# A change to a kernel

A Trainium2 kernel in Tile for eight cores. Each change is traced through the code before it is run; then its result is given, and at the end why.

## The inputs

From the reference program:

~~~python
D_MODEL = 4096
BATCH = 1
SEQ = 256
DEPTH = 1
CHUNK = 64
W_A = 4096
H_A = 16
BW_A = W_A // H_A
CONV_W = 4
LRU_C = 8.0
W_B = 4096
G_B = 16
DG_B = W_B // G_B
SPATIAL = 128
MIX = W_A + W_B
IN_COLS = 2 * W_A + 3 * W_B
EPS = 1e-6
kernel_name = "hybrid_rglru_gmlp_parallel_heads"
_drawn_inputs = setup_float32
def setup_float32(seed: int = 0) -> dict:
    key = jax.random.key(0)
    ks = jax.random.split(key, 16)
    f32 = jnp.float32
    x = jax.random.normal(ks[0], (BATCH, SEQ, D_MODEL), f32)
    norm_g = 1.0 + 0.1 * jax.random.normal(ks[1], (DEPTH, D_MODEL), f32)
    w_in = jax.random.normal(ks[2], (DEPTH, D_MODEL, IN_COLS), f32) * D_MODEL ** -0.5
    conv_w = jax.random.normal(ks[3], (DEPTH, CONV_W, W_A), f32) * CONV_W ** -0.5
    conv_b = 0.01 * jax.random.normal(ks[4], (DEPTH, W_A), f32)
    w_gate_a = jax.random.normal(ks[5], (DEPTH, H_A, BW_A, BW_A), f32) * BW_A ** -0.5
    b_gate_a = 0.01 * jax.random.normal(ks[6], (DEPTH, H_A, BW_A), f32)
    w_gate_x = jax.random.normal(ks[7], (DEPTH, H_A, BW_A, BW_A), f32) * BW_A ** -0.5
    b_gate_x = 0.01 * jax.random.normal(ks[8], (DEPTH, H_A, BW_A), f32)
    u0 = jax.random.uniform(ks[9], (DEPTH, W_A), f32, minval=0.9, maxval=0.999)
    a0 = u0 ** (1.0 / LRU_C)
    lru_lambda = jnp.log(a0) - jnp.log1p(-a0)
    ln_v_g = 1.0 + 0.1 * jax.random.normal(ks[10], (DEPTH, W_B), f32)
    ln_v_b = 0.01 * jax.random.normal(ks[11], (DEPTH, W_B), f32)
    w_spatial = 0.5 * jax.random.normal(ks[12], (DEPTH, G_B, SPATIAL, SPATIAL), f32) * SPATIAL ** -0.5
    b_spatial = 1.0 + 0.1 * jax.random.normal(ks[13], (DEPTH, G_B, SPATIAL), f32)
    w_out = jax.random.normal(ks[14], (DEPTH, MIX, D_MODEL), f32) * MIX ** -0.5
    final_g = 1.0 + 0.1 * jax.random.normal(ks[15], (D_MODEL,), f32)
    return {"x": x, "norm_g": norm_g, "w_in": w_in, "conv_w": conv_w, "conv_b": conv_b,
            "w_gate_a": w_gate_a, "b_gate_a": b_gate_a, "w_gate_x": w_gate_x, "b_gate_x": b_gate_x,
            "lru_lambda": lru_lambda, "ln_v_g": ln_v_g, "ln_v_b": ln_v_b,
            "w_spatial": w_spatial, "b_spatial": b_spatial, "w_out": w_out, "final_g": final_g}
def setup_float32(seed=0):
    import zlib
    import numpy as np
    out = dict(_drawn_inputs(seed))
    spreads = {}
    factors = {'conv_b': 3.766, 'b_gate_a': 64.0, 'b_gate_x': 64.0, 'ln_v_g': 5.115, 'ln_v_b': 58.885}
    for name, (base, spread) in spreads.items():
        noise = np.random.default_rng([zlib.crc32(name.encode()), seed]).standard_normal(out[name].shape)
        drawn = base * np.exp(spread * noise) if base else spread * noise
        out[name] = __import__('jax').numpy.asarray(drawn.astype(out[name].dtype))
    for name, factor in factors.items():
        out[name] = (out[name] * factor).astype(out[name].dtype)
    return out
def setup_inputs():
    return {k: jnp.asarray(v).astype(jnp.bfloat16) for k, v in setup_float32(0).items()}
~~~

## The kernel

This version passes the check below. Lines that stand in the diff are not repeated here, as marked.

~~~python
# ... lines 1 to 6 stand in the diff
AF = mybir.ActivationFunctionType
ALU = mybir.AluOpType
AXL = mybir.AxisListType
D = 4096
S = 256
CW = 512
NK = 32
EPS = 1e-6
def input_shard_spec():
    return {
        "conv_w": (None, None, AX),
        "conv_b": (None, AX),
        "w_gate_a": (None, AX, None, None),
        "b_gate_a": (None, AX, None),
        "w_gate_x": (None, AX, None, None),
        "b_gate_x": (None, AX, None),
        "lru_lambda": (None, AX),
        "ln_v_g": (None, AX),
        "ln_v_b": (None, AX),
        "w_spatial": (None, AX, None, None),
        "b_spatial": (None, AX, None),
        "w_out": (None, None, AX),
        "final_g": (AX,),
    }
def kernel(tc, ins, outs):
    nc = tc.nc
    out = outs[0]
    V, A, P, T, SP = nc.vector, nc.scalar, nc.gpsimd, nc.tensor, nc.sync
# ... lines 35 to 43 stand in the diff
        xp_ = es.enter_context(tc.sbuf_pool(name="xtp", bufs=2))
        tp = es.enter_context(tc.sbuf_pool(name="tp", bufs=2))
# ... lines 46 to 77 stand in the diff
                V.tensor_reduce(acc[:], sq[:].rearrange("p k t -> p t k"), axis=AXL.X, op=ALU.add)
            else:
# ... lines 80 to 213 stand in the diff
            for (z, wg_) in ((zr, wga), (zi, wgx)):
                for jt in range(2):
                    for it in range(2):
                        T.matmul(z[:, jt * S:(jt + 1) * S], lhsT=wg_[:, h, it, jt * 128:(jt + 1) * 128],
                                 rhs=xcb[:, h * 2 + it, :], start=(it == 0), stop=(it == 1))
# ... lines 219 to 329 stand in the diff
~~~

## The check

Each version is built for the chip and then run in the instruction-level simulator with its race detector on. The run must end, and the outputs must be finite and agree with the reference within bounds. A version can fail by a data race, a semaphore race, a deadlock, NaN or inf, wrong values, a read of memory that it has not written, or a refusal by the build. The simulator fills memory that was never written with NaN and refuses most reads of bytes that still belong to an earlier tile. Tile gives a tile its slot at its first write; tiles of one tag take their slots in the order in which the code first writes them, while other ready work may be reordered; a deadlock over slots is found when the kernel is built.

## Change 1, to the kernel above

~~~diff
--- before.py
+++ after.py
@@ -1,6 +1,7 @@
 import numpy as np
 import concourse.bass as bass
 from concourse import mybir
+from contextlib import ExitStack
 AX = ("core_a", "core_b", "hbm")
 BF = mybir.dt.bfloat16
 F32 = mybir.dt.float32
@@ -35,9 +36,8 @@
     ident_np = np.eye(128, dtype=np.float32)
     sel_np = np.zeros((128, 2), dtype=np.float32)
     for p in range(16):
-        sel_np[p, p % 2] = 1.0
+        sel_np[p, p % 2] = 1.0 / D
     cst = nc.inline_tensor(np.concatenate([ident_np, sel_np], axis=1), name="cst_tab")
-    from contextlib import ExitStack
     with ExitStack() as es:
         cp = es.enter_context(tc.sbuf_pool(name="cp", bufs=1))
         wp = es.enter_context(tc.sbuf_pool(name="wp", bufs=14))
@@ -46,32 +46,49 @@
         ps = es.enter_context(tc.psum_pool(name="ps", bufs=8))
         def bank(nm):
             return ps.tile([128, 512], F32, name=nm, tag="bank")
-        pid = SP.partition_id()
         x2 = ins["x"][0]
         w_in = ins["w_in"][0].rearrange("(kt p) c -> p kt c", p=128)
         w_out = ins["w_out"][0].rearrange("(kt p) c -> p kt c", p=128)
+        pid = SP.partition_id()
+        es.enter_context(tc.manual_schedule())
+        def half(t, ct):
+            return t[ct // 2][:, (ct % 2) * S:(ct % 2 + 1) * S]
+        def load_w(sec, ck, pieces=((0, 4),)):
+            t = wp.tile([128, 4, CW], BF, name=f"w{sec}_{ck}", tag="w")
+            for a, b in pieces:
+                SP.dma_start(out=t[:, a:b, :], in_=w_in[:, ck * 4 + a:ck * 4 + b, bass.ds(pid * CW + sec * D, CW)])
+            return t
+        def load_wo(ck):
+            t = wp.tile([128, 4, CW], BF, name=f"wo{ck}", tag="w")
+            SP.dma_start(out=t[:], in_=w_out[:, ck * 4:ck * 4 + 4, :])
+            return t
+        wz = cp.tile([128, 256], BF, name="wz")
+        P.memset(wz[:], 0.0)
+        ones = cp.tile([128, 128], F32, name="ones")
+        P.memset(ones[:], 1.0 / D)
+        onesb = cp.tile([1, 128], BF, name="onesb")
+        P.memset(onesb[:], 1.0)
         gT = cp.tile([128, 1, 32], BF, name="gT")
-        A.dma_start_transpose(out=gT[:], in_=ins["norm_g"][0].rearrange("(k p) -> k p", p=128))
+        SP.dma_start_transpose(out=gT[:], in_=ins["norm_g"][0].rearrange("(k p) -> k p", p=128))
+        xT = {}
+        def load_x(c, pieces=((0, 4),)):
+            t = xp_.tile([128, 4, S], BF, name=f"xT{c}", tag="xT")
+            xT[c] = t
+            for a, b in pieces:
+                SP.dma_start_transpose(out=t[:, a:b, :], in_=x2[:, c * 512 + a * 128:c * 512 + b * 128])
+        warm = bank("warm")
+        for i in range(12):
+            T.matmul(warm[:, 0:256], lhsT=wz[:, 0:128], rhs=wz[:], start=True, stop=True, skip_group_check=True)
         gTf = cp.tile([128, 32], F32, name="gTf")
-        V.tensor_copy(gTf[:], gT[:, 0, :])
-        xT = []
-        for c in range(8):
-            t = xp_.tile([128, 4, S], BF, name=f"xT{c}", tag="xT")
-            A.dma_start_transpose(out=t[:], in_=x2[:, c * 512:(c + 1) * 512])
-            xT.append(t)
-        def load_w(sec, ck):
-            t = wp.tile([128, 4, CW], BF, name=f"w{sec}_{ck}", tag="w")
-            SP.dma_start(out=t[:], in_=w_in[:, ck * 4:ck * 4 + 4, bass.ds(pid * CW + sec * D, CW)])
-            return t
         acc = cp.tile([128, S], F32, name="acc")
-        hT = []
-        for c in range(8):
-            h = cp.tile([128, 4, S], BF, name=f"hT{c}")
+        hT = {}
+        def prep_x(c):
+            h = cp.tile([128, 4, S], BF, name=f"hT{c}", tag=f"h{c}")
             for k in range(4):
                 kt = c * 4 + k
                 V.tensor_scalar(out=h[:, k, :], in0=xT[c][:, k, :], scalar1=gTf[:, kt:kt + 1],
                                 scalar2=None, op0=ALU.mult)
-            hT.append(h)
+            hT[c] = h
             sq = tp.tile([128, 4, S], F32, name=f"sq{c}", tag="big")
             A.activation(sq[:], xT[c][:], AF.Square)
             if c == 0:
@@ -80,134 +97,166 @@
                 pr = tp.tile([128, S], F32, name=f"pr{c}", tag="sm", bufs=6)
                 V.tensor_reduce(pr[:], sq[:].rearrange("p k t -> p t k"), axis=AXL.X, op=ALU.add)
                 P.tensor_tensor(out=acc[:], in0=acc[:], in1=pr[:], op=ALU.add)
+        def chan_mm(dst, w, ck, k):
+            kt = ck * 4 + k
+            for ct in range(4):
+                T.matmul(half(dst, ct), lhsT=w[:, k, ct * 128:(ct + 1) * 128], rhs=hT[ck][:, k, :],
+                         start=(kt == 0 and ct % 2 == 0), stop=(kt == NK - 1), skip_group_check=True)
         xa_ps = [bank("xa0"), bank("xa1")]
         v_ps = [bank("v0"), bank("v1")]
         ga_ps = [bank("ga0"), bank("ga1")]
-        def chan_mm(dst, w, ck, k):
-            kt = ck * 4 + k
-            for ct in range(4):
-                T.matmul(dst[ct // 2][:, (ct % 2) * S:(ct % 2 + 1) * S],
-                         lhsT=w[:, k, ct * 128:(ct + 1) * 128], rhs=hT[ck][:, k, :],
-                         start=(kt == 0 and ct % 2 == 0), stop=(kt == NK - 1), skip_group_check=True)
+        par = cp.tile([32, 128], BF, name="par")
+        ctab = cp.tile([128, 130], F32, name="ctab")
+        ident = ctab[:, 0:128]
+        identb = cp.tile([128, 128], BF, name="identb")
+        wga = cp.tile([128, 2, 2, 256], BF, name="wga")
+        wgx = cp.tile([128, 2, 2, 256], BF, name="wgx")
+        wsp = cp.tile([128, 2, 128], BF, name="wsp")
+        bsp = cp.tile([1, 256], BF, name="bsp")
+        lng = cp.tile([128, CW], BF, name="lng")
+        lnb = cp.tile([128, CW], BF, name="lnb")
+        fgb = cp.tile([128, CW], BF, name="fgb")
+        xo = cp.tile([128, 2, CW], BF, name="xo")
+        pT = cp.tile([128, 32], F32, name="pT")
+        hb = cp.tile([128, 8], F32, name="hb")
+        spl = cp.tile([128, 4], F32, name="spl")
+        cneg = cp.tile([128, 4], F32, name="cneg")
+        cpos = cp.tile([128, 4], F32, name="cpos")
+        wsT = cp.tile([128, 2, 128], BF, name="wsT")
+        rbc = cp.tile([128, S], F32, name="rbc")
+        rtok = cp.tile([128, 2], F32, name="rtok")
+        cw = lambda k, ct: pT[:, k * 4 + ct:k * 4 + ct + 1]
+        cb = lambda ct: pT[:, 16 + ct:17 + ct]
+        def small_loads(ck):
+            if ck == 2:
+                SP.dma_start(out=ctab[:], in_=cst[:, :])
+                SP.dma_start(out=par[0:16, :], in_=ins["conv_w"][0].rearrange("k (c p) -> (k c) p", p=128))
+                SP.dma_start(out=par[16:20, :], in_=ins["conv_b"][0].rearrange("(c p) -> c p", p=128))
+                SP.dma_start(out=par[20:24, :], in_=ins["lru_lambda"][0].rearrange("(c p) -> c p", p=128))
+                SP.dma_start(out=par[24:28, :], in_=ins["b_gate_a"][0].rearrange("h (c p) -> (h c) p", p=128))
+                SP.dma_start(out=par[28:32, :], in_=ins["b_gate_x"][0].rearrange("h (c p) -> (h c) p", p=128))
+            if ck == 3:
+                SP.dma_start(out=wsp[:], in_=ins["w_spatial"][0].rearrange("g i j -> i g j"))
+                SP.dma_start(out=bsp[:], in_=ins["b_spatial"][:, :, :].rearrange("a g i -> a (g i)"))
+            if ck == 4:
+                for h in range(2):
+                    SP.dma_start(out=wga[:, h], in_=ins["w_gate_a"][0, h].rearrange("(it p) j -> p it j", p=128))
+                    SP.dma_start(out=wgx[:, h], in_=ins["w_gate_x"][0, h].rearrange("(it p) j -> p it j", p=128))
+            if ck == 6:
+                SP.dma_start(out=lng[:], in_=ins["ln_v_g"][:, :].to_broadcast([128, CW]))
+                SP.dma_start(out=lnb[:], in_=ins["ln_v_b"][:, :].to_broadcast([128, CW]))
+        wq = {}
+        load_x(0, ((0, 2),))
+        wq[0, 0] = wp.tile([128, 4, CW], BF, name="w0_0", tag="w")
+        for a, b in ((0, 1), (1, 2)):
+            SP.dma_start(out=wq[0, 0][:, a:b, :], in_=w_in[:, a:b, bass.ds(pid * CW, CW)])
+        SP.dma_start_transpose(out=xT[0][:, 2:4, :], in_=x2[:, 256:512])
+        SP.dma_start(out=wq[0, 0][:, 2:4, :], in_=w_in[:, 2:4, bass.ds(pid * CW, CW)])
+        wq[3, 0] = load_w(3, 0, ((0, 2), (2, 4)))
+        wq[1, 0] = load_w(1, 0)
+        load_x(1)
+        for sec in (0, 3, 1):
+            wq[sec, 1] = load_w(sec, 1)
+        V.tensor_copy(gTf[:], gT[:, 0, :])
         for ck in range(8):
-            wx, wv, wg = load_w(0, ck), load_w(3, ck), load_w(1, ck)
+            prep_x(ck)
+            if ck + 2 < 8:
+                load_x(ck + 2)
+                for sec in (0, 3, 1):
+                    wq[sec, ck + 2] = load_w(sec, ck + 2)
+                small_loads(ck + 2)
+            wx, wv, wg = wq[0, ck], wq[3, ck], wq[1, ck]
             for k in range(4):
                 chan_mm(xa_ps, wx, ck, k)
+            if ck == 4:
+                V.tensor_copy(identb[:], ident)
+                pps = bank("pps")
+                T.matmul(pps[:, 0:32], lhsT=par[0:32, :], rhs=identb[0:32, 0:32], start=True, stop=True)
+                V.tensor_copy(pT[:], pps[:, 0:32])
+                V.tensor_scalar(out=hb[:], in0=pT[:, 24:32], scalar1=0.5, scalar2=None, op0=ALU.mult)
+                A.activation(spl[:], pT[:, 20:24], AF.Softplus, scale=-1.0)
+                V.tensor_scalar(out=cneg[:], in0=spl[:], scalar1=-4.0, scalar2=None, op0=ALU.mult)
+                V.tensor_scalar(out=cpos[:], in0=spl[:], scalar1=4.0, scalar2=None, op0=ALU.mult)
+            if ck == 5:
+                for g in range(2):
+                    wps = ps.tile([128, 128], BF, name=f"wps{g}", tag="bank")
+                    T.transpose(wps[:], wsp[:, g, :], identb[:])
+                    V.tensor_copy(wsT[:, g, :], wps[:])
+                P.memset(wsT[64:128, :, 0:64], 0.0)
             for k in range(4):
                 for b in range(2):
                     T.matmul(v_ps[b][:], lhsT=hT[ck][:, k, b * 128:(b + 1) * 128], rhs=wv[:, k, :],
                              start=(ck == 0 and k == 0), stop=(ck == 7 and k == 3))
+            if ck == 7:
+                sps = bank("sps")
+                T.matmul(sps[:, 0:256], lhsT=ones[:], rhs=acc[:], start=True, stop=True, skip_group_check=True)
+                for b in range(2):
+                    T.matmul(sps[:, 256 + b:257 + b], lhsT=acc[:, b * 128:(b + 1) * 128], rhs=ones[:, 0:1],
+                             start=False, stop=True, skip_group_check=True)
+                P.tensor_scalar(out=rtok[:], in0=sps[:, 256:258], scalar1=EPS, scalar2=-0.5, op0=ALU.add, op1=ALU.pow)
+                P.tensor_scalar(out=rbc[:], in0=sps[:, 0:256], scalar1=EPS, scalar2=-0.5, op0=ALU.add, op1=ALU.pow)
             for k in range(4):
                 chan_mm(ga_ps, wg, ck, k)
-        ctab = cp.tile([128, 130], F32, name="ctab")
-        P.dma_start(out=ctab[:], in_=cst[:, :])
-        ident = ctab[:, 0:128]
-        identb = cp.tile([128, 128], BF, name="identb")
-        P.tensor_copy(identb[:], ident)
-        ones = cp.tile([128, 128], F32, name="ones")
-        P.memset(ones[:], 1.0)
-        onesb = cp.tile([1, 128], BF, name="onesb")
-        P.memset(onesb[:], 1.0)
-        epst = cp.tile([128, 1], F32, name="epst")
-        P.memset(epst[:], EPS)
-        par = cp.tile([32, 128], BF, name="par")
-        P.dma_start(out=par[0:16, :], in_=ins["conv_w"][0].rearrange("k (c p) -> (k c) p", p=128))
-        P.dma_start(out=par[16:20, :], in_=ins["conv_b"][0].rearrange("(c p) -> c p", p=128))
-        P.dma_start(out=par[20:24, :], in_=ins["lru_lambda"][0].rearrange("(c p) -> c p", p=128))
-        P.dma_start(out=par[24:28, :], in_=ins["b_gate_a"][0].rearrange("h (c p) -> (h c) p", p=128))
-        P.dma_start(out=par[28:32, :], in_=ins["b_gate_x"][0].rearrange("h (c p) -> (h c) p", p=128))
-        wga = cp.tile([128, 2, 2, 256], BF, name="wga")
-        wgx = cp.tile([128, 2, 2, 256], BF, name="wgx")
-        for h in range(2):
-            P.dma_start(out=wga[:, h], in_=ins["w_gate_a"][0, h].rearrange("(it p) j -> p it j", p=128))
-            P.dma_start(out=wgx[:, h], in_=ins["w_gate_x"][0, h].rearrange("(it p) j -> p it j", p=128))
-        wsp = cp.tile([128, 2, 128], BF, name="wsp")
-        P.dma_start(out=wsp[:], in_=ins["w_spatial"][0].rearrange("g i j -> i g j"))
-        bsp = cp.tile([1, 256], BF, name="bsp")
-        P.dma_start(out=bsp[:], in_=ins["b_spatial"][:, :, :].rearrange("a g i -> a (g i)"))
-        lng = cp.tile([128, CW], BF, name="lng")
-        lnb = cp.tile([128, CW], BF, name="lnb")
-        fgb = cp.tile([128, CW], BF, name="fgb")
-        P.dma_start(out=lng[:], in_=ins["ln_v_g"][:, :].to_broadcast([128, CW]))
-        P.dma_start(out=lnb[:], in_=ins["ln_v_b"][:, :].to_broadcast([128, CW]))
-        P.dma_start(out=fgb[:], in_=ins["final_g"][:].rearrange("(a c) -> a c", a=1).to_broadcast([128, CW]))
-        pps = bank("pps")
-        T.matmul(pps[:, 0:32], lhsT=par[0:32, :], rhs=identb[0:32, 0:32], start=True, stop=True)
-        pT = cp.tile([128, 32], F32, name="pT")
-        V.tensor_copy(pT[:], pps[:, 0:32])
-        cw = lambda k, ct: pT[:, k * 4 + ct:k * 4 + ct + 1]
-        cb = lambda ct: pT[:, 16 + ct:17 + ct]
-        hb = cp.tile([128, 8], F32, name="hb")
-        V.tensor_scalar(out=hb[:], in0=pT[:, 24:32], scalar1=0.5, scalar2=None, op0=ALU.mult)
-        spl = cp.tile([128, 4], F32, name="spl")
-        A.activation(spl[:], pT[:, 20:24], AF.Softplus, scale=-1.0)
-        cneg = cp.tile([128, 4], F32, name="cneg")
-        cpos = cp.tile([128, 4], F32, name="cpos")
-        V.tensor_scalar(out=cneg[:], in0=spl[:], scalar1=-4.0, scalar2=None, op0=ALU.mult)
-        V.tensor_scalar(out=cpos[:], in0=spl[:], scalar1=4.0, scalar2=None, op0=ALU.mult)
-        wsT = cp.tile([128, 2, 128], BF, name="wsT")
-        for g in range(2):
-            wps = ps.tile([128, 128], BF, name=f"wps{g}", tag="bank")
-            T.transpose(wps[:], wsp[:, g, :], identb[:])
-            V.tensor_copy(wsT[:, g, :], wps[:])
-        P.memset(wsT[64:128, :, 0:64], 0.0)
-        sps = bank("sps")
-        T.matmul(sps[:, 0:256], lhsT=ones[:], rhs=acc[:], start=True, stop=True)
-        rbc = cp.tile([128, S], F32, name="rbc")
-        rsq = cp.tile([128, S], F32, name="rsq")
-        A.activation(rsq[:], sps[:, 0:256], AF.Sqrt, scale=1.0 / D, bias=epst[:])
-        V.reciprocal(rbc[:], rsq[:])
-        sps2 = bank("sps2")
-        for b in range(2):
-            T.matmul(sps2[:, b:b + 1], lhsT=acc[:, b * 128:(b + 1) * 128], rhs=ones[:, 0:1], start=True, stop=True)
-        rtk = cp.tile([128, 2], F32, name="rtk")
-        A.activation(rtk[:], sps2[:, 0:2], AF.Sqrt, scale=1.0 / D, bias=epst[:])
-        rtok = cp.tile([128, 2], F32, name="rtok")
-        V.reciprocal(rtok[:], rtk[:])
+        wu = [load_w(2, ck) for ck in range(8)]
+        SP.dma_start(out=fgb[:], in_=ins["final_g"][:].rearrange("(a c) -> a c", a=1).to_broadcast([128, CW]))
+        SP.dma_start(out=xo[:], in_=x2.rearrange("(b p) c -> p b c", p=128)[:, :, bass.ds(pid * CW, CW)])
+        wb = [load_w(4, ck) for ck in range(8)]
+        wo = [load_wo(ck) for ck in range(16)]
+        st_all = cp.tile([16, S], F32, name="st_all")
+        allA = cp.tile([128, 8, 1024], BF, name="allA")
+        allB = cp.tile([128, 8, 1024], BF, name="allB")
+        gath = [cp.tile([128, 8, 257], F32, name="gath0"),
+                cp.tile([128, 8, 129], F32, name="gath1"),
+                cp.tile([128, 8, 129], F32, name="gath2")]
+        cc = es.enter_context(tc.collective(
+            replica_groups=[list(range(8))],
+            shared_outs=[st_all[:], allA[:], allB[:]] + [g[:] for g in gath], sems=6))
         vg = cp.tile([128, 2, CW], F32, name="vg")
         vst = cp.tile([128, 2, 2], F32, name="vst")
         for b in range(2):
             A.activation(vg[:, b, :], v_ps[b][:], AF.Gelu, scale=rtok[:, b:b + 1], accum_out=vst[:, b, 0:1])
+        for b in range(2):
             vsq = tp.tile([128, CW], F32, name=f"vsq{b}", tag="big")
             A.activation(vsq[:], vg[:, b, :], AF.Square, accum_out=vst[:, b, 1:2])
-        tps = bank("tps")
-        for b in range(2):
-            T.matmul(tps[0:2, b * 128:(b + 1) * 128], lhsT=vst[:, b, :], rhs=ident, start=True, stop=True)
-        strow = cp.tile([2, S], F32, name="strow")
-        V.tensor_copy(strow[:], tps[0:2, 0:256])
-        st_all = cp.tile([16, S], F32, name="st_all")
-        allA = cp.tile([128, 8, 1024], BF, name="allA")
-        allB = cp.tile([128, 8, 1024], BF, name="allB")
-        gath = [cp.tile([128, 8, 257], F32, name=f"gath{b}") for b in range(2)]
-        cc = es.enter_context(tc.collective(
-            replica_groups=[list(range(8))],
-            shared_outs=[st_all[:], allA[:], allB[:], gath[0][:], gath[1][:]], sems=5))
-        inc = cc.remote_dma_broadcast_einops(st_all[:], strow[:], remote_sem=cc.sems[0], repeat="R k f -> S (R k) f")
-        cc.wait_inc(cc.sems[0], inc, acquire=[st_all[:]])
         xpad = cp.tile([128, 4, S + 3], F32, name="xpad")
         P.memset(xpad[:, :, 0:3], 0.0)
         xc = cp.tile([128, 4, S], F32, name="xc")
         xcb = cp.tile([128, 4, S], BF, name="xcb")
-        for ct in range(4):
-            V.tensor_tensor(out=xpad[:, ct, 3:], in0=xa_ps[ct // 2][:, (ct % 2) * S:(ct % 2 + 1) * S], in1=rbc[:], op=ALU.mult)
+        xg = cp.tile([128, 4, S], F32, name="xg", tag="xg")
+        tg = cp.tile([128, 4, S], F32, name="tg", tag="tg")
+        yg = cp.tile([128, 4, S], BF, name="yg")
+        for ct in range(4):
+            V.tensor_tensor(out=xpad[:, ct, 3:], in0=half(xa_ps, ct), in1=rbc[:], op=ALU.mult)
+        for ct in range(4):
             A.activation(xc[:, ct, :], xpad[:, ct, 3:S + 3], AF.Identity, scale=cw(3, ct), bias=cb(ct))
+        for ct in range(4):
             for k in range(3):
                 V.scalar_tensor_tensor(out=xc[:, ct, :], in0=xpad[:, ct, k:k + S], scalar=cw(k, ct), in1=xc[:, ct, :],
                                        op0=ALU.mult, op1=ALU.add)
             P.tensor_copy(xcb[:, ct, :], xc[:, ct, :])
         u_ps = [bank("u0"), bank("u1")]
-        gb_ps = [bank("gb0"), bank("gb1")]
-        for ck in range(8):
-            wu = load_w(2, ck)
-            for k in range(4):
-                chan_mm(u_ps, wu, ck, k)
+        for ck in range(2):
+            for k in range(4):
+                chan_mm(u_ps, wu[ck], ck, k)
+        tps = bank("tps")
+        for b in range(2):
+            T.matmul(tps[0:2, b * 128:(b + 1) * 128], lhsT=vst[:, b, :], rhs=ident, start=True, stop=True)
+        strow = cp.tile([2, S], F32, name="strow")
+        A.copy(strow[:], tps[0:2, 0:256])
+        inc = cc.remote_dma_broadcast_einops(st_all[:], strow[:], remote_sem=cc.sems[0], repeat="R k f -> S (R k) f")
+        cc.wait_inc(cc.sems[0], inc, acquire=[st_all[:]])
+        for ck in range(2, 4):
+            for k in range(4):
+                chan_mm(u_ps, wu[ck], ck, k)
+        for ct in range(4):
+            V.tensor_tensor(out=xg[:, ct, :], in0=half(ga_ps, ct), in1=rbc[:], op=ALU.mult)
+            A.activation(tg[:, ct, :], xg[:, ct, :], AF.Tanh, scale=0.5)
         ya = cp.tile([128, 4, S], BF, name="ya")
         ab = cp.tile([128, 4, S], F32, name="ab", tag="ab")
         th = cp.tile([128, 4, S], F32, name="th", tag="th")
         trr = cp.tile([128, 4, S], F32, name="trr", tag="trr")
         tii = cp.tile([128, 4, S], F32, name="tii", tag="tii")
-        hh = cp.tile([128, 4, S], F32, name="hh")
-        yg = cp.tile([128, 4, S], BF, name="yg")
+        hh = cp.tile([128, 4, S], F32, name="hh", tag="xg")
         for h in range(2):
             zr = bank(f"zr{h}")
             zi = bank(f"zi{h}")
@@ -219,111 +268,138 @@
             for jt in range(2):
                 ct = h * 2 + jt
                 A.activation(trr[:, ct, :], zr[:, jt * S:(jt + 1) * S], AF.Tanh, scale=0.5, bias=hb[:, ct:ct + 1])
+            for jt in range(2):
+                ct = h * 2 + jt
                 A.activation(tii[:, ct, :], zi[:, jt * S:(jt + 1) * S], AF.Tanh, scale=0.5, bias=hb[:, 4 + ct:5 + ct])
+        V.scalar_tensor_tensor(out=yg[:], in0=tg[:], scalar=1.0, in1=xg[:], op0=ALU.add, op1=ALU.mult)
         for ct in range(4):
             A.activation(ab[:, ct, :], trr[:, ct, :], AF.Exp, scale=cneg[:, ct:ct + 1], bias=cneg[:, ct:ct + 1])
             A.activation(th[:, ct, :], trr[:, ct, :], AF.Tanh, scale=cpos[:, ct:ct + 1], bias=cpos[:, ct:ct + 1])
-            xg = tp.tile([128, S], F32, name=f"xg{ct}", tag="sm", bufs=6)
-            tg = tp.tile([128, S], F32, name=f"tg{ct}", tag="sm", bufs=6)
-            V.tensor_tensor(out=xg[:], in0=ga_ps[ct // 2][:, (ct % 2) * S:(ct % 2 + 1) * S], in1=rbc[:], op=ALU.mult)
-            A.activation(tg[:], xg[:], AF.Tanh, scale=0.5)
-            V.scalar_tensor_tensor(out=yg[:, ct, :], in0=tg[:], scalar=1.0, in1=xg[:], op0=ALU.add, op1=ALU.mult)
-            V.tensor_tensor(out=trr[:, ct, :], in0=ab[:, ct, :], in1=ab[:, ct, :], op=ALU.mult)
-            V.scalar_tensor_tensor(out=th[:, ct, :], in0=trr[:, ct, :], scalar=1.0, in1=th[:, ct, :], op0=ALU.add, op1=ALU.mult)
             V.scalar_tensor_tensor(out=tii[:, ct, :], in0=tii[:, ct, :], scalar=1.0, in1=xc[:, ct, :], op0=ALU.add, op1=ALU.mult)
-        A.activation(th[:], th[:], AF.Sqrt, scale=0.25)
-        for ct in range(4):
-            V.tensor_tensor(out=tii[:, ct, :], in0=tii[:, ct, :], in1=th[:, ct, :], op=ALU.mult)
-            V.tensor_tensor_scan(out=hh[:, ct, :], data0=ab[:, ct, :], data1=tii[:, ct, :], initial=0.0, op0=ALU.mult, op1=ALU.add)
-            V.scalar_tensor_tensor(out=ya[:, ct, :], in0=yg[:, ct, :], scalar=0.5, in1=hh[:, ct, :], op0=ALU.mult, op1=ALU.mult)
+        for h in range(2):
+            r = slice(h * 2, h * 2 + 2)
+            V.tensor_tensor(out=trr[:, r, :], in0=ab[:, r, :], in1=ab[:, r, :], op=ALU.mult)
+            V.scalar_tensor_tensor(out=th[:, r, :], in0=trr[:, r, :], scalar=1.0, in1=th[:, r, :], op0=ALU.add, op1=ALU.mult)
+            P.tensor_scalar(out=th[:, r, :], in0=th[:, r, :], scalar1=0.25, scalar2=0.5, op0=ALU.mult, op1=ALU.pow)
+            V.tensor_tensor(out=tii[:, r, :], in0=tii[:, r, :], in1=th[:, r, :], op=ALU.mult)
+            for ct in range(h * 2, h * 2 + 2):
+                V.tensor_tensor_scan(out=hh[:, ct, :], data0=ab[:, ct, :], data1=tii[:, ct, :], initial=0.0, op0=ALU.mult, op1=ALU.add)
+            V.scalar_tensor_tensor(out=ya[:, r, :], in0=yg[:, r, :], scalar=0.5, in1=hh[:, r, :], op0=ALU.mult, op1=ALU.mult)
+        for ck in range(4, 8):
+            for k in range(4):
+                chan_mm(u_ps, wu[ck], ck, k)
         inc = cc.remote_dma_broadcast_einops(allA[:], ya[:].rearrange("p c t -> p (c t)"), remote_sem=cc.sems[1], repeat="R p f -> S p R f")
         cc.wait_inc(cc.sems[1], inc, acquire=[allA[:]])
+        gb_ps = [bank("gb0"), bank("gb1")]
+        gu = cp.tile([128, 4, S], BF, name="gu")
+        pp = cp.tile([128, 4, S], BF, name="pp")
+        yb = cp.tile([128, 4, S], BF, name="yb")
+        for ck in range(1):
+            for k in range(4):
+                chan_mm(gb_ps, wb[ck], ck, k)
         sts = bank("sts")
         for b in range(2):
             T.matmul(sts[:, b * 2:b * 2 + 2], lhsT=st_all[:, b * 128:(b + 1) * 128], rhs=ctab[0:16, 128:130], start=True, stop=True)
         mv = cp.tile([128, 2, 2], F32, name="mv")
-        V.tensor_scalar(out=mv[:].rearrange("p a b -> p (a b)"), in0=sts[:, 0:4], scalar1=1.0 / D, scalar2=None, op0=ALU.mult)
+        V.tensor_copy(mv[:].rearrange("p a b -> p (a b)"), sts[:, 0:4])
         m2 = cp.tile([128, 2], F32, name="m2")
         V.tensor_tensor(out=m2[:], in0=mv[:, :, 0], in1=mv[:, :, 0], op=ALU.mult)
         var = cp.tile([128, 2], F32, name="var")
         V.tensor_tensor(out=var[:], in0=mv[:, :, 1], in1=m2[:], op=ALU.subtract)
-        V.tensor_scalar(out=var[:], in0=var[:], scalar1=0.0, scalar2=None, op0=ALU.max)
-        sd = cp.tile([128, 2], F32, name="sd")
-        A.activation(sd[:], var[:], AF.Sqrt, bias=epst[:])
+        V.tensor_scalar(out=var[:], in0=var[:], scalar1=0.0, scalar2=EPS, op0=ALU.max, op1=ALU.add)
         rs = cp.tile([128, 2], F32, name="rs")
-        V.reciprocal(rs[:], sd[:])
+        P.tensor_scalar(out=rs[:], in0=var[:], scalar1=-0.5, scalar2=None, op0=ALU.pow)
         vn = cp.tile([128, 2, CW], BF, name="vn")
         for b in range(2):
             V.tensor_scalar(out=vg[:, b, :], in0=vg[:, b, :], scalar1=mv[:, b, 0:1], scalar2=rs[:, b:b + 1],
                             op0=ALU.subtract, op1=ALU.mult)
             P.tensor_tensor(out=vg[:, b, :], in0=vg[:, b, :], in1=lng[:], op=ALU.mult)
             P.tensor_tensor(out=vn[:, b, :], in0=vg[:, b, :], in1=lnb[:], op=ALU.add)
-        gu = cp.tile([128, 4, S], BF, name="gu")
-        pp = cp.tile([128, 4, S], BF, name="pp")
-        yb = cp.tile([128, 4, S], BF, name="yb")
-        for ck in range(8):
-            wb = load_w(4, ck)
-            for k in range(4):
-                chan_mm(gb_ps, wb, ck, k)
+        xu = cp.tile([128, 4, S], F32, name="xu", tag="tg")
+        for ct in range(4):
+            V.tensor_tensor(out=xu[:, ct, :], in0=half(u_ps, ct), in1=rbc[:], op=ALU.mult)
+            A.activation(gu[:, ct, :], xu[:, ct, :], AF.Gelu)
+        for ck in range(1, 5):
+            for k in range(4):
+                chan_mm(gb_ps, wb[ck], ck, k)
         for g in range(2):
             s_ps = bank(f"s{g}")
             for dt_ in range(2):
                 ct = g * 2 + dt_
-                xu = tp.tile([128, S], F32, name=f"xu{ct}", tag="sm", bufs=6)
-                V.tensor_tensor(out=xu[:], in0=u_ps[ct // 2][:, (ct % 2) * S:(ct % 2 + 1) * S], in1=rbc[:], op=ALU.mult)
-                A.activation(gu[:, ct, :], xu[:], AF.Gelu)
                 for b in range(2):
                     o = s_ps[:, dt_ * S + b * 128:dt_ * S + (b + 1) * 128]
                     T.matmul(o, lhsT=vn[:, b, ct * 128:(ct + 1) * 128], rhs=wsT[:, g, :], start=True, stop=False)
                     T.matmul(o, lhsT=onesb[:, :], rhs=bsp[:, g * 128:(g + 1) * 128], start=False, stop=True)
-            for dt_ in range(2):
-                ct = g * 2 + dt_
-                V.tensor_tensor(out=pp[:, ct, :], in0=s_ps[:, dt_ * S:(dt_ + 1) * S], in1=gu[:, ct, :], op=ALU.mult)
-        for ct in range(4):
-            xb = tp.tile([128, S], F32, name=f"xb{ct}", tag="sm", bufs=6)
-            tb = tp.tile([128, S], F32, name=f"tb{ct}", tag="sm", bufs=6)
-            V.tensor_tensor(out=xb[:], in0=gb_ps[ct // 2][:, (ct % 2) * S:(ct % 2 + 1) * S], in1=rbc[:], op=ALU.mult)
-            A.activation(tb[:], xb[:], AF.Tanh, scale=0.5)
-            V.scalar_tensor_tensor(out=xb[:], in0=tb[:], scalar=1.0, in1=xb[:], op0=ALU.add, op1=ALU.mult)
-            V.scalar_tensor_tensor(out=yb[:, ct, :], in0=xb[:], scalar=0.5, in1=pp[:, ct, :], op0=ALU.mult, op1=ALU.mult)
+            V.tensor_tensor(out=pp[:, g * 2:g * 2 + 2, :], in0=s_ps[:].rearrange("p (c t) -> p c t", c=2),
+                            in1=gu[:, g * 2:g * 2 + 2, :], op=ALU.mult)
+        for ck in range(5, 8):
+            for k in range(4):
+                chan_mm(gb_ps, wb[ck], ck, k)
+        xb = cp.tile([128, 4, S], F32, name="xb", tag="ab")
+        tb = cp.tile([128, 4, S], F32, name="tb", tag="th")
+        for ct in range(4):
+            V.tensor_tensor(out=xb[:, ct, :], in0=half(gb_ps, ct), in1=rbc[:], op=ALU.mult)
+            A.activation(tb[:, ct, :], xb[:, ct, :], AF.Tanh, scale=0.5)
+        for h in range(2):
+            r = slice(h * 2, h * 2 + 2)
+            V.scalar_tensor_tensor(out=xb[:, r, :], in0=tb[:, r, :], scalar=1.0, in1=xb[:, r, :], op0=ALU.add, op1=ALU.mult)
+            V.scalar_tensor_tensor(out=yb[:, r, :], in0=xb[:, r, :], scalar=0.5, in1=pp[:, r, :], op0=ALU.mult, op1=ALU.mult)
         inc = cc.remote_dma_broadcast_einops(allB[:], yb[:].rearrange("p c t -> p (c t)"), remote_sem=cc.sems[2], repeat="R p f -> S p R f")
         cc.wait_inc(cc.sems[2], inc, acquire=[allB[:]])
-        wB = []
-        xo = cp.tile([128, 2, CW], BF, name="xo")
-        SP.dma_start(out=xo[:], in_=x2.rearrange("(b p) c -> p b c", p=128)[:, :, bass.ds(pid * CW, CW)])
-        o_ps = [bank("o0"), bank("o1")]
+        o_ps = [bank("o0"), bank("o1a"), bank("o1b")]
+        ob = [(o_ps[0], 0, 0, 512), (o_ps[1], 1, 0, 256), (o_ps[2], 1, 256, 512)]
+        def omm(j, all_, ck, k, w, start, stop):
+            t, b, c0, c1 = ob[j]
+            T.matmul(t[:, 0:c1 - c0], lhsT=all_[:, ck, k * S + b * 128:k * S + (b + 1) * 128], rhs=w[:, k, c0:c1],
+                     start=start, stop=stop)
         for ck in range(8):
-            t = wp.tile([128, 4, CW], BF, name=f"woA{ck}", tag="w")
-            SP.dma_start(out=t[:], in_=w_out[:, ck * 4:ck * 4 + 4, :])
-            for k in range(4):
-                for b in range(2):
-                    T.matmul(o_ps[b][:], lhsT=allA[:, ck, k * S + b * 128:k * S + (b + 1) * 128], rhs=t[:, k, :],
-                             start=(ck == 0 and k == 0), stop=False)
-        for ck in range(8):
-            t = wp.tile([128, 4, CW], BF, name=f"woB{ck}", tag="w")
-            SP.dma_start(out=t[:], in_=w_out[:, 32 + ck * 4:32 + ck * 4 + 4, :])
-            wB.append(t)
-        for b in range(2):
+            for k in range(4):
+                for j in range(3):
+                    omm(j, allA, ck, k, wo[ck], ck == 0 and k == 0, False)
+        for j in (1, 2):
+            t, b, c0, c1 = ob[j]
+            T.matmul(t[:, 0:c1 - c0], lhsT=identb[:], rhs=xo[:, b, c0:c1], start=False, stop=False)
+        def b_half(j):
             for ck in range(8):
                 for k in range(4):
-                    T.matmul(o_ps[b][:], lhsT=allB[:, ck, k * S + b * 128:k * S + (b + 1) * 128], rhs=wB[ck][:, k, :],
-                             start=False, stop=(ck == 7 and k == 3))
-            y = tp.tile([128, CW], F32, name=f"y{b}", tag="big")
-            V.tensor_tensor(out=y[:], in0=o_ps[b][:], in1=xo[:, b, :], op=ALU.add)
-            snd = cp.tile([128, 257], F32, name=f"snd{b}")
-            ysq = tp.tile([128, CW], F32, name=f"ysq{b}", tag="big")
-            A.activation(ysq[:], y[:], AF.Square, accum_out=snd[:, 256:257])
-            V.tensor_tensor(out=snd[:, 0:256].bitcast(BF), in0=y[:], in1=fgb[:], op=ALU.mult)
-            inc = cc.remote_dma_broadcast_einops(gath[b][:], snd[:], remote_sem=cc.sems[3 + b], repeat="R p f -> S p R f")
-            cc.wait_inc(cc.sems[3 + b], inc, acquire=[gath[b][:]])
-            tot = tp.tile([128, 1], F32, name=f"tot{b}", tag="tot")
-            V.tensor_reduce(tot[:], gath[b][:, :, 256], axis=AXL.X, op=ALU.add)
-            A.activation(tot[:], tot[:], AF.Sqrt, scale=1.0 / D, bias=epst[:])
-            rf = tp.tile([128, 1], F32, name=f"rf{b}", tag="rf")
-            V.reciprocal(rf[:], tot[:])
-            f0 = cp.tile([128, 4, CW], BF, name=f"fin{b}a", tag=("ab", "trr")[b])
-            f1 = cp.tile([128, 4, CW], BF, name=f"fin{b}b", tag=("th", "tii")[b])
-            V.tensor_scalar(out=f0[:], in0=gath[b][:, 0:4, 0:256].bitcast(BF), scalar1=rf[:], scalar2=None, op0=ALU.mult)
-            A.activation(f1[:], gath[b][:, 4:8, 0:256].bitcast(BF), AF.Copy, scale=rf[:])
-            SP.dma_start(out=out[0, b * 128:(b + 1) * 128, 0:2048], in_=f0[:].rearrange("p r c -> p (r c)"))
-            A.dma_start(out=out[0, b * 128:(b + 1) * 128, 2048:4096], in_=f1[:].rearrange("p r c -> p (r c)"))
+                    omm(j, allB, ck, k, wo[8 + ck], False, ck == 7 and k == 3)
+        def finish(j, src):
+            t, b, c0, c1 = ob[j]
+            n = c1 - c0
+            snd = cp.tile([128, n // 2 + 1], F32, name=f"snd{j}")
+            ysq = tp.tile([128, n], F32, name=f"ysq{j}", tag="big")
+            A.activation(ysq[:], src, AF.Square, scale=1.0 / 64.0, accum_out=snd[:, n // 2:n // 2 + 1])
+            V.tensor_tensor(out=snd[:, 0:n // 2].bitcast(BF), in0=src, in1=fgb[:, c0:c1], op=ALU.mult)
+            inc = cc.remote_dma_broadcast_einops(gath[j][:], snd[:], remote_sem=cc.sems[3 + j], repeat="R p f -> S p R f")
+            cc.wait_inc(cc.sems[3 + j], inc, acquire=[gath[j][:]])
+        b_half(0)
+        y0 = tp.tile([128, CW], F32, name="y0", tag="big")
+        V.tensor_tensor(out=y0[:], in0=o_ps[0][:], in1=xo[:, 0, :], op=ALU.add)
+        finish(0, y0[:])
+        b_half(1)
+        rf = [cp.tile([128, 1], F32, name=f"rf{b}") for b in range(2)]
+        tot = cp.tile([128, 2], F32, name="tot")
+        V.tensor_reduce(rf[0][:], gath[0][:, :, 256], axis=AXL.X, op=ALU.add)
+        P.tensor_scalar(out=rf[0][:], in0=rf[0][:], scalar1=EPS, scalar2=-0.5, op0=ALU.add, op1=ALU.pow)
+        f0 = [cp.tile([128, 2, CW], BF, name=f"f0_{q}", tag=f"h{q}") for q in range(4)]
+        for q in range(4):
+            V.tensor_scalar(out=f0[q][:], in0=gath[0][:, 2 * q:2 * q + 2, 0:256].bitcast(BF), scalar1=rf[0][:], scalar2=None, op0=ALU.mult)
+            SP.dma_start(out=out[0, 0:128, q * 1024:(q + 1) * 1024], in_=f0[q][:].rearrange("p r c -> p (r c)"))
+        finish(1, o_ps[1][:, 0:256])
+        b_half(2)
+        finish(2, o_ps[2][:, 0:256])
+        V.tensor_reduce(tot[:, 0:1], gath[1][:, :, 128], axis=AXL.X, op=ALU.add)
+        V.tensor_reduce(tot[:, 1:2], gath[2][:, :, 128], axis=AXL.X, op=ALU.add)
+        V.scalar_tensor_tensor(out=rf[1][:], in0=tot[:, 0:1], scalar=EPS, in1=tot[:, 1:2], op0=ALU.add, op1=ALU.add)
+        P.tensor_scalar(out=rf[1][:], in0=rf[1][:], scalar1=-0.5, scalar2=None, op0=ALU.pow)
+        f1 = [cp.tile([128, 2, CW], BF, name=f"f1_{q}", tag=f"h{q + 4}") for q in range(4)]
+        for q in range(4):
+            for j in (1, 2):
+                o = f1[q][:, :, (j - 1) * 256:j * 256]
+                i = gath[j][:, 2 * q:2 * q + 2, 0:128].bitcast(BF)
+                if q == 3:
+                    A.activation(o, i, AF.Copy, scale=rf[1][:])
+                else:
+                    V.tensor_scalar(out=o, in0=i, scalar1=rf[1][:], scalar2=None, op0=ALU.mult)
+        for q in (0, 3, 1, 2):
+            (SP if q % 2 == 0 else A).dma_start(out=out[0, 128:256, q * 1024:(q + 1) * 1024], in_=f1[q][:].rearrange("p r c -> p (r c)"))
~~~

### Trace

1. Diff in order.
- Header: `ExitStack` import moves up; `sel_np` becomes `1.0 / D`.
- Set-up: `tc.manual_schedule()`, `half`, `load_w` with pieces, `load_wo`, `wz`, `ones` at `1.0 / D`, and all transposing loads now on `SP`. `warm` takes a "bank" slot for 12 matmuls. `hT` becomes a dict with tags `h0`..`h7`.
- Main loop: prefetch two chunks ahead through `xtp` (2 buffers) and tag "w" (14 buffers), with small loads on SP. `pps`, `wps0/1` and `sps` move inside the loop. `rtok` and `rbc` are now made by `P.tensor_scalar` with `pow`.
- After it: loads `wu`, `wb`, `wo`; three gather tiles; 6 semaphores; `xg/tg` tags shared with `hh/xu`; `ab/th` shared with `xb/tb`.
- Gate A: `P.tensor_scalar` with `pow` replaces Sqrt; the scan is kept.
- Statistics: `rs` by pow on P; spatial part on 2-channel slices.
- Output: banks `o0`, `o1a`, `o1b`, residual through `identb`, three `finish` calls, `f0/f1` in tags `h0`..`h7`.

2. Input loads. Are `xT[0]` pieces written before `prep_x(0)`? `load_x(0, ((0, 2),))` covers k 0 and 1, and `SP.dma_start_transpose(out=xT[0][:, 2:4, :], in_=x2[:, 256:512])` covers k 2 and 3. For w0_0, pieces (0,1), (1,2) and `2:4` cover all four. `gTf` is written by `V.tensor_copy(gTf[:], gT[:, 0, :])` ahead of the loop. All the transposes named are on one queue, so the two-stream corruption of which the Trainium skill's DMA page warns has no second stream here.

3. Slots of "xT" and "w". First trip: `prep_x(0)` reads xT0, then `load_x(2)` takes xT0's slot. The middle trip ck=3 loads xT5 after reading xT3; ck=6 and 7 load nothing. Tag "w": 24 loads before and in the loop, 8 `wu`, 8 `wb`, 16 `wo`, 56 in all. Load n reuses the slot of n−14. The last `wo` load, index 55, needs index 41, which is `wo[1]`, freed by the allA matmuls. Those need `wo[0..7]`, indices 40..47, whose slots come from 26..33: `wu[2..7]` and `wb[0..1]`, all read earlier on TensorE. No cycle is seen; the output stores stand after these loads on SP.

4. PSUM slots, 8. `warm`, `xa`×2, `v`×2, `ga`×2 make 7, and `pps` makes 8. `wps0`, `wps1` and `sps` can use what `warm` and `pps` leave, since `warm` has no reader and `pps` is read by one VectorE copy. Later `u0/u1` follow the reads of `v` and `xa`; the four `z` banks follow `tps` and the `ga` reads. `gb`, `sts`, `s` and `o` follow evacuations in program order. No excess found.

5. The sps bank. `T.matmul(sps[:, 0:256], ..., start=True...)` clears the bits of the bank, and the two one-column matmuls with `start=False` write columns 256 and 257, whose bits are clear, so they overwrite. That is right by the Trainium skill's PSUM page. `ones` carries 1/D, so sps holds the mean of squares. `acc` is complete: all eight `prep_x` calls precede ck=7's matmul.

6. Who reads sps? `P.tensor_scalar(out=rtok[:], in0=sps[:, 256:258], scalar1=EPS, scalar2=-0.5, op0=ALU.add, op1=ALU.pow)` and then `P.tensor_scalar(out=rbc[:], in0=sps[:, 0:256], ...)`. `P` is bound by `V, A, P, T, SP = nc.vector, nc.scalar, nc.gpsimd, nc.tensor, nc.sync`, so it is GpSimd. `sps = bank("sps")` comes from `ps.tile([128, 512], F32, ...)`, and `ps` is `tc.psum_pool(name="ps", bufs=8)`. So in0 is a PSUM operand on GpSimd. The Trainium skill's PSUM page says GpSimd has no PSUM read or write port, and that such an operand fails the back end's verifier. Is it perhaps copied to SBUF between? No: nothing stands between the matmuls and the P instructions, and `P` is never rebound in the lines printed. The engine is written by hand, so no `nc.any` choice can move it. The removed code read the same sums through `A.activation(rsq[:], sps[:, 0:256], AF.Sqrt, ...)`, which ScalarE may do.

7. The other P instructions, for the same fault. `th` with `pow` is SBUF to SBUF; `rs` reads `var`, SBUF; `rf` reads SBUF; `xcb` copies `xc`, SBUF; `vg`, `vn` SBUF. Only the two reads of `sps` touch PSUM. `identb` is now copied by V from SBUF.

8. Space. Bytes per partition: tag "w" 57344, "xT" 4096, "big" 8192, "sm" 6144. In `cp`: constants, h tiles, weights and parameters 32000; `st_all` 1024; `allA/allB` 32768; gathers 8224+4128+4128=16480; `vg`+`vst` 4128; `xpad` 4160; `xc/xcb` 6144; `xg/tg/yg` 10240; `strow` 1024; `ya` 2048; ab, th, trr, tii 16384; gu, pp, yb 6144; statistics 128; `vn` 2048; `snd` 2144; `rf/tot` 96. That makes 136960 for `cp` and 212736 in all, against about 208 KiB. It fits, narrowly, if padding is 32 bytes a tile.

9. Values after this. `sel_np` at 1/D replaces the 1/D in `mv`; `ysq` with scale 1/64 gives squares over 4096, matching D. `rf[1]` adds EPS once and both totals. `f0` in tags h0..h3 is 2×512 bf16 = 2048 bytes, like `hT`. `xb` in tag "ab" follows the last read of `ab` by the scans. `o1a`/`o1b` get `xo` through `identb` before their `b_half`, and `finish` reads them after stop.

10. Weighing. The GpSimd read of PSUM is certain on every schedule and is met at build, before any simulated value exists. The tight space total is a second possible refusal of the same kind, but the sum fits. Loads, slots and values showed no other fault. The forecast is that the build refuses the kernel at `P.tensor_scalar(out=rtok[:], in0=sps[:, 256:258], ...)`.

Verdict before the run: the build refuses it (chance of passing: 4 in 100).

### Result

The version was refused by the build.

~~~text
AssertionError: tensor_scalar on nc.gpsimd: op0=add and op1=pow must each be one of bypass, add, subtract, mult, max, min, is_equal, is_gt, is_ge, is_le, is_lt, the Pool engine's TENSOR_SCALAR op set (neuron-cc: NCC_IXCG966 "Instruction engine check failed (Pool)"; a bit-vector op pair is a Vector-engine-only form there, NCC_IBIR766). not_equal and the bit-vector ops run on nc.vector.tensor_scalar; divide, pow, mod and abs_max on neither engine's tensor_scalar
~~~

## Trying a fix

The message refuses nc.gpsimd's tensor_scalar with op0=add and op1=pow, and adds that neither engine's tensor_scalar has pow. The first such line traced is `rtok`, then `rbc`; change 1 brought both in. No step of the trace checked the op set. Step 6 named the same two lines for another fault, GpSimd reading `sps` in PSUM, which also needs mending. The same slip stands in four more lines: `th` (mult, pow), `rs`, `rf[0]` and `rf[1]`. A repair has to supply a reciprocal square root in five cases and sqrt(0.25*x) in one, with PSUM read by VectorE or ScalarE. VectorE's add of EPS, the `AF.Sqrt` activation and `V.reciprocal`, in place, do that with no new tile; moving pow to VectorE would be refused too.

~~~diff
--- before.py
+++ after.py
@@ -194,6 +194,10 @@
                     T.matmul(sps[:, 256 + b:257 + b], lhsT=acc[:, b * 128:(b + 1) * 128], rhs=ones[:, 0:1],
                              start=False, stop=True, skip_group_check=True)
-                P.tensor_scalar(out=rtok[:], in0=sps[:, 256:258], scalar1=EPS, scalar2=-0.5, op0=ALU.add, op1=ALU.pow)
-                P.tensor_scalar(out=rbc[:], in0=sps[:, 0:256], scalar1=EPS, scalar2=-0.5, op0=ALU.add, op1=ALU.pow)
+                V.tensor_scalar(out=rtok[:], in0=sps[:, 256:258], scalar1=EPS, scalar2=None, op0=ALU.add)
+                V.tensor_scalar(out=rbc[:], in0=sps[:, 0:256], scalar1=EPS, scalar2=None, op0=ALU.add)
+                A.activation(rtok[:], rtok[:], AF.Sqrt)
+                A.activation(rbc[:], rbc[:], AF.Sqrt)
+                V.reciprocal(rtok[:], rtok[:])
+                V.reciprocal(rbc[:], rbc[:])
             for k in range(4):
                 chan_mm(ga_ps, wg, ck, k)
@@ -281,5 +285,5 @@
             V.tensor_tensor(out=trr[:, r, :], in0=ab[:, r, :], in1=ab[:, r, :], op=ALU.mult)
             V.scalar_tensor_tensor(out=th[:, r, :], in0=trr[:, r, :], scalar=1.0, in1=th[:, r, :], op0=ALU.add, op1=ALU.mult)
-            P.tensor_scalar(out=th[:, r, :], in0=th[:, r, :], scalar1=0.25, scalar2=0.5, op0=ALU.mult, op1=ALU.pow)
+            A.activation(th[:, r, :], th[:, r, :], AF.Sqrt, scale=0.25)
             V.tensor_tensor(out=tii[:, r, :], in0=tii[:, r, :], in1=th[:, r, :], op=ALU.mult)
             for ct in range(h * 2, h * 2 + 2):
@@ -309,5 +313,6 @@
         V.tensor_scalar(out=var[:], in0=var[:], scalar1=0.0, scalar2=EPS, op0=ALU.max, op1=ALU.add)
         rs = cp.tile([128, 2], F32, name="rs")
-        P.tensor_scalar(out=rs[:], in0=var[:], scalar1=-0.5, scalar2=None, op0=ALU.pow)
+        A.activation(rs[:], var[:], AF.Sqrt)
+        V.reciprocal(rs[:], rs[:])
         vn = cp.tile([128, 2, CW], BF, name="vn")
         for b in range(2):
@@ -381,5 +386,7 @@
         tot = cp.tile([128, 2], F32, name="tot")
         V.tensor_reduce(rf[0][:], gath[0][:, :, 256], axis=AXL.X, op=ALU.add)
-        P.tensor_scalar(out=rf[0][:], in0=rf[0][:], scalar1=EPS, scalar2=-0.5, op0=ALU.add, op1=ALU.pow)
+        V.tensor_scalar(out=rf[0][:], in0=rf[0][:], scalar1=EPS, scalar2=None, op0=ALU.add)
+        A.activation(rf[0][:], rf[0][:], AF.Sqrt)
+        V.reciprocal(rf[0][:], rf[0][:])
         f0 = [cp.tile([128, 2, CW], BF, name=f"f0_{q}", tag=f"h{q}") for q in range(4)]
         for q in range(4):
@@ -392,5 +399,6 @@
         V.tensor_reduce(tot[:, 1:2], gath[2][:, :, 128], axis=AXL.X, op=ALU.add)
         V.scalar_tensor_tensor(out=rf[1][:], in0=tot[:, 0:1], scalar=EPS, in1=tot[:, 1:2], op0=ALU.add, op1=ALU.add)
-        P.tensor_scalar(out=rf[1][:], in0=rf[1][:], scalar1=-0.5, scalar2=None, op0=ALU.pow)
+        A.activation(rf[1][:], rf[1][:], AF.Sqrt)
+        V.reciprocal(rf[1][:], rf[1][:])
         f1 = [cp.tile([128, 2, CW], BF, name=f"f1_{q}", tag=f"h{q + 4}") for q in range(4)]
         for q in range(4):
~~~

No pow is left, and `sps` is read by VectorE alone. Every Sqrt input already holds EPS, or needs none, as `th`, so no bias tile is added and the space total of 212736 bytes stands. The in-place steps wait on one another through their tiles. What could still show is a second fault hidden behind the early refusal: the tight space, or a slot deadlock of the 16 `wo` loads under the manual schedule. Those counts came out clean, so passing is likelier than not. Chance of passing: 68 in 100.

The patched version passed the check.

The run confirms that the patched version builds and agrees with the reference; it was not run on a chip. The patch cures the fault: none of the six calls with `pow` is left, and the formulas are unchanged. It gives up GpSimd as the engine for this arithmetic, with VectorE and ScalarE doing it instead. No run tested one hunk alone, nor the PSUM refusal by itself. For `sps`, ScalarE could also have read PSUM directly.

## Why change 1 failed

The rule that decides the case comes from the message: `tensor_scalar` on `nc.gpsimd` takes only the ops of its list. The version before the change held to it, since it used no `pow`: it made its roots with `A.activation` and `AF.Sqrt`, and inverted them with `V.reciprocal` where an inverse was needed. The bar on GpSimd reading PSUM is a separate rule, which no run shows by itself.

On a chip. The build refuses this version, so no program exists and nothing reaches a chip.

The trace in hindsight. The forecast reached the refusal by another cause. Step 6 chose the line likely blamed, but for its PSUM operand; the message objects to `pow`. The PSUM objection is sound, since GpSimd has no PSUM port, but not run: the assertion stopped on the ops, and the patched version lacks that read.

Step 7 went through "`th` with `pow` is SBUF to SBUF; `rs` reads `var`, SBUF" and tested memory only, never the ops, so step 10's account of the faults was incomplete.

Recounted, the `cp` sum of 136960 and the total of 212736 hold. The patched version adds no tile to that and builds, which settles the doubt about space.

To carry over. When a change moves arithmetic to `nc.gpsimd.tensor_scalar`, check each `op0` and `op1` against that engine's op set as well as the operand's memory; by the message `pow` is refused there and in VectorE's `tensor_scalar` too, and a PSUM operand is barred on GpSimd, whatever the ops.
